# A change to a kernel

A Trainium2 kernel in raw Bass. Each change is traced through the code before it is run; then its result is given, and at the end why.

## The inputs

From the reference program:

~~~python
D_MODEL = 1024
BATCH = 1
SEQ = 1024
DEPTH = 2
N_A_LAYERS = DEPTH // 2
N_B_LAYERS = DEPTH - N_A_LAYERS
PLE_DIM = 256
CONV_WIDTH = 31
CONV_EXPAND = 2
CONV_CH = CONV_EXPAND * D_MODEL
HEAD_DIM = 64
N_HEADS = D_MODEL // HEAD_DIM
ATTN_WIDTH = N_HEADS * HEAD_DIM
DILATION_GROUPS = ((128, 1), (512, 4), (2048, 16))
N_GROUPS = len(DILATION_GROUPS)
ROPE_THETA = 500000.0
ROPE_DIM = HEAD_DIM // 4
EPS = 1e-6
NEG_INF = -1e30
kernel_name = "yoco_conformer_dilated_hybrid"
_drawn_inputs = setup_inputs
def setup_inputs(seed: int = 0) -> dict:
    key = jax.random.key(seed)
    ks = jax.random.split(key, 20)
    f32 = jnp.float32
    def nrm(k, shape, fan_in):
        return jax.random.normal(k, shape, f32) * (fan_in ** -0.5)
    def gain(k, shape):
        return 1.0 + 0.02 * jax.random.normal(k, shape, f32)
    return {
        "x": jax.random.normal(ks[0], (BATCH, SEQ, D_MODEL), f32),
        "p": jax.random.normal(ks[1], (DEPTH, BATCH, SEQ, PLE_DIM), f32),
        "norm_g": gain(ks[2], (DEPTH, D_MODEL)),
        "w_in_a": nrm(ks[3], (N_A_LAYERS, D_MODEL, 3 * CONV_CH), D_MODEL),
        "conv_w": nrm(ks[4], (N_A_LAYERS, CONV_WIDTH, CONV_CH), CONV_WIDTH),
        "conv_b": 0.02 * jax.random.normal(ks[5], (N_A_LAYERS, CONV_CH), f32),
        "ln_g": gain(ks[6], (N_A_LAYERS, CONV_CH)),
        "ln_b": 0.02 * jax.random.normal(ks[7], (N_A_LAYERS, CONV_CH), f32),
        "w_out_a": nrm(ks[8], (N_A_LAYERS, CONV_CH, D_MODEL), CONV_CH),
        "kv_norm_g": gain(ks[9], (D_MODEL,)),
        "w_kv": nrm(ks[10], (D_MODEL, 2 * ATTN_WIDTH), D_MODEL),
        "k_norm_g": gain(ks[11], (HEAD_DIM,)),
        "w_in_b": nrm(ks[12], (N_B_LAYERS, D_MODEL, (N_GROUPS + 1) * ATTN_WIDTH), D_MODEL),
        "q_norm_g": gain(ks[13], (N_B_LAYERS, N_GROUPS, HEAD_DIM)),
        "w_out_b": nrm(ks[14], (N_B_LAYERS, ATTN_WIDTH, D_MODEL), ATTN_WIDTH),
        "ple_norm_g": gain(ks[15], (DEPTH, D_MODEL)),
        "w_ple_gate": nrm(ks[16], (DEPTH, D_MODEL, D_MODEL), D_MODEL),
        "w_ple_proj": nrm(ks[17], (DEPTH, PLE_DIM, D_MODEL), PLE_DIM),
    }
def setup_inputs(seed=0):
    import zlib
    import numpy as np
    out = dict(_drawn_inputs(seed))
    spreads = {}
    factors = {'norm_g': 6.3,
     'conv_b': 4.745,
     'ln_g': 8.0,
     'ln_b': 8.0,
     'kv_norm_g': 8.0,
     'k_norm_g': 8.0,
     'q_norm_g': 8.0,
     'ple_norm_g': 8.0}
    for name, (base, spread) in spreads.items():
        noise = np.random.default_rng([zlib.crc32(name.encode()), seed]).standard_normal(out[name].shape)
        drawn = base * np.exp(spread * noise) if base else spread * noise
        out[name] = __import__('jax').numpy.asarray(drawn.astype(out[name].dtype))
    for name, factor in factors.items():
        out[name] = (out[name] * factor).astype(out[name].dtype)
    return out
~~~

## The kernel

This version passes the check below. Parts that the changes do not touch are left out, as marked.

~~~python
from contextlib import ExitStack
import numpy as np
import concourse.bass as bass
from concourse import mybir
F32 = mybir.dt.float32
F32R = mybir.dt.float32r
BF16 = mybir.dt.bfloat16
ALU = mybir.AluOpType
ACT = mybir.ActivationFunctionType
AX = mybir.AxisListType
P = 128
D = 1024
S = 1024
CH = 2 * D
TAPS = 31
HEAD = 64
ROPE = HEAD // 4
PLE = 256
GROUPS = 3
EPS = 1e-6
HALF = 512
KT = D // P
CT = CH // P
PK = PLE // P
PAIRS = KT
# ... lines 26 to 33 left out
B_K = B_V + KT
B_QG = B_K + KT
# ... lines 36 to 42 left out
V_CB = V_KV + KT
V_LNG = V_CB + CT
V_LNB = V_LNG + CT
V_KG = V_LNB + CT
V_QG = V_KG + 1
V_CW = V_QG + GROUPS
VECS = V_CW + CT * TAPS
RES = 4
QB = S // HALF
SPAN = 128
STEPS = [(b, hh, r) for b in range(QB) for hh in range(2) for r in range(RES)]
# ... lines 54 to 58 left out
def build(nc, xT, pT, vecs_in, w_in, cs_in, ident_in, blk_in, hind_in, mask_in, out):
# ... lines 60 to 62 left out
    o_dram = nc.dram_tensor("o_dram", (KT * P, S), F32, kind="Internal").ap()
    h_dram = nc.dram_tensor("h_dram", (P, KT * S), F32, kind="Internal").ap()
    with ExitStack() as ctx:
        KB = 1024
# ... lines 67 to 73 left out
        H_AT, U_AT, Y_AT, W_AT, T_AT = 0, 32 * KB, 96 * KB, 160 * KB, 184 * KB
# ... lines 75 to 77 left out
        YR = at("YR", [P, CT, S], F32R, Y_AT)
# ... lines 79 to 86 left out
        ident = at("ident", [P, P], F32, t); t += 512
        ident_b = at("ident_b", [P, P], BF16, t); t += 256
        hind = at("hind", [P, 2], F32, t); t += 32
        eps_d = at("eps_d", [P, 2], F32, t); t += 32
        stat = at("stat", [P, 96], F32, t); t += 384
# ... lines 92 to 99 left out
        part = at("part", [P, 2, S], F32, H_AT + 16 * KB + 256)
# ... lines 101 to 103 left out
        sg = at("sg", [P, 2, S], F32, T2 + 6 * KB)
        otok = at("otok", [P, QB * RES, P], F32, T2 + 14 * KB)
        small = at("small", [P, 16], F32, T2 + 18 * KB)
        lsum = at("lsum", [P, 2], F32, T2 + 18 * KB + 64)
        cos = at("cos", [P, S], F32, H_AT)
        sin = at("sin", [P, S], F32, H_AT + 4 * KB)
        raw_g = at("raw_g", [P, S], F32, H_AT + 8 * KB)
        sqr = at("sqr", [P, S], F32, H_AT + 12 * KB)
        r_k = at("r_k", [P, S], F32, H_AT + 16 * KB)
        shuf = at("shuf", [P, S], F32, H_AT + 20 * KB)
        roped = at("roped", [P, S], F32, H_AT + 24 * KB)
        obuf = at("obuf", [P, S], F32, H_AT + 28 * KB)
# ... lines 116 to 118 left out
        qbuf = at("qbuf", [P, 2, GROUPS, S], F32, U_AT + 24 * KB)
# ... lines 120 to 122 left out
        psum = ctx.enter_context(nc.psum_tensor("psum", [P, 8 * HALF], F32))
        G = [psum[:, 0:S], psum[:, S:2 * S]]
# ... lines 125 to 127 left out
        SC = psum[:, 2 * HALF:5 * HALF]
        PT = psum[:, 5 * HALF:7 * HALF]
        MISC = psum[:, 7 * HALF:8 * HALF]
        def sem(name):
            return ctx.enter_context(nc.semaphore(name))
        w_raw_in = [sem(f"w_raw_in{s}") for s in range(2)]
        w_hi_done = sem("w_hi_done")
        w_split = sem("w_split")
        zero_set = sem("zero_set")
        gemm_done = sem("gemm_done")
        c_vecs, c_x, c_misc, c_ones = sem("c_vecs"), sem("c_x"), sem("c_misc"), sem("c_ones")
        n_sq, n_root, n_rec, n_tmp, n_hi, n_lo = (sem(s) for s in ("n_sq", "n_root", "n_rec", "n_tmp", "n_hi", "n_lo"))
        stat0 = sem("stat0")
        sig_ready, glu_ready, conv_step, y_ready = (sem(s) for s in ("sig_ready", "glu_ready", "conv_step", "y_ready"))
        z_ready, z_stored, sq_ready, stat_ready = (sem(s) for s in ("z_ready", "z_stored", "sq_ready", "stat_ready"))
        sums_zero, part_first, prod_ready, part_add, sum_add, sq_add, x_back = (
            sem(s) for s in ("sums_zero", "part_first", "prod_ready", "part_add", "sum_add", "sq_add", "x_back"))
        glu_pad, mean_copied, conv_odd = sem("glu_pad"), sem("mean_copied"), sem("conv_odd")
        ln_step, ln_root, ln_rec = sem("ln_step"), sem("ln_root"), sem("ln_rec")
        z_back = [sem("z_back0"), sem("z_back1")]
        y_cent, y_norm, y_silu, yz_ready, yz_hi, yz_lo = (sem(s) for s in ("y_cent", "y_norm", "y_silu", "yz_ready", "yz_hi", "yz_lo"))
        h_mix, h_sq, h_stat = sem("h_mix"), sem("h_sq"), sem("h_stat")
        p_in, p_hi, p_lo, proj_done, pp_ready = (sem(s) for s in ("p_in", "p_hi", "p_lo", "proj_done", "pp_ready"))
        gate_sig, gate_mul, h_gate, g_sq, g_stat = (sem(s) for s in ("gate_sig", "gate_mul", "h_gate", "g_sq", "g_stat"))
        v_ready, h_stored, rope_in = (sem(s) for s in ("v_ready", "h_stored", "rope_in"))
# ... lines 153 to 161 stand in the diff
        sc_ready, sc_max, m_chain, p_ready, p_sum = (sem(s) for s in ("sc_ready", "sc_max", "m_chain", "p_ready", "p_sum"))
        pt_ready, pt_copied, o_ready, l_chain, o_tok = (sem(s) for s in ("pt_ready", "pt_copied", "o_ready", "l_chain", "o_tok"))
        ot_ready, o_gated, o_stored = sem("ot_ready"), sem("o_gated"), sem("o_stored")
        o_back, h_back, o_hi, o_lo = sem("o_back"), sem("h_back"), sem("o_hi"), sem("o_lo")
        out_done = sem("out_done")
        block = ctx.enter_context(nc.Block())
        @block.sync
        def _(sp):
            def load(n, s):
                sp.dma_start(W_raw[:, s, :], w_in[bass.ds(n * P, P), :]).then_inc(w_raw_in[s], 16)
# ... lines 172 to 179 left out
        def _(pool):
            def split(n, j, s, reuse):
                pool.wait_ge(w_raw_in[s], (j + 1) * 16)
                if reuse:
                    pool.wait_ge(gemm_done, n - 1)
                pool.tensor_tensor(zero[:, 1:2], zero[:, 0:1], zero[:, 0:1], ALU.add)
# ... lines 186 to 197 left out
            def add_products(c, par, lo, hi):
                for k in range(lo, hi):
# ... lines 200 to 204 left out
                    pool.tensor_tensor(part[:, par, :], part[:, par, :], prod[:, k % 2, :],
                                       ALU.add).then_inc(part_add, 1)
# ... lines 207 to 244 left out
        def _(pe):
            def block_gemm(n, slot, acc, hi, lo, tiles, start=True, stop=True, ready=None):
                pe.wait_ge(w_split, n + 1)
                last = None
                for i, (wk, xk) in enumerate(tiles):
                    if ready is not None:
                        pe.wait_ge(ready[0], ready[1] + i + 1)
                    cols = slice(wk * P, wk * P + P)
                    parts = ((W_hi, hi), (W_hi, lo), (W_lo, hi))
                    for j, (w, x) in enumerate(parts):
                        for h in range(2):
                            half = slice(h * HALF, h * HALF + HALF)
                            last = pe.matmul(acc[:, half], w[:, slot, cols], x[:, xk, half],
                                             start=start and i == 0 and j == 0,
                                             stop=stop and i == len(tiles) - 1 and j == 2)
                return last
            full = [(k, k) for k in range(KT)]
            U_hi, U_lo = U[:, 0:KT, :], U[:, KT:2 * KT, :]
            Y_hi, Y_lo = YR[:, 0:KT, :], YR[:, KT:2 * KT, :]
            def add_stat(lhsT, squares, acc, start, stop, signal):
                for h in range(2):
                    half = slice(h * HALF, h * HALF + HALF)
                    last = pe.matmul(acc[:, half], lhsT, squares[:, half], start=start, stop=stop,
# ... lines 268 to 317 left out
            def ple(layer, b_proj, b_gate, with_stat):
                done, root = layer * KT, 8 * (1 if layer == 0 else 4)
                for m in range(KT):
# ... lines 321 to 326 left out
                    last = block_gemm(b_proj + m // 4, m // 4, G[m % 2], YR[:, PK:2 * PK, :],
# ... lines 328 to 332 left out
                def gate(m, par, lead):
                    if lead:
                        pe.wait_ge(pp_ready, done + KT - 1 + par)
                    else:
                        pe.wait_ge(gate_sig, m + (done - 1))
                    block_gemm(m + b_gate, par, G[par], U_hi, U_lo, full,
                               ready=(n_lo, root) if lead and par == 0 else None).then_inc(gemm_done, 1)
# ... lines 340 to 351 left out
            def value(m, par, lead):
# ... lines 353 to 356 left out
                block_gemm(m + B_V, par, G[par], U_hi, U_lo, full,
                           ready=(n_lo, 16) if lead and par == 0 else None).then_inc(gemm_done, 1)
# ... lines 359 to 366 left out
            def key(m, par, lead):
# ... lines 368 to 371 left out
                block_gemm(m + B_K, par, G[par], U_hi, U_lo, full).then_inc(gemm_done, 1)
            pe.wait_ge(c_misc, 48)
            pe.wait_ge(c_ones, 5)
            key(0, 0, True)
            key(1, 1, True)
            key_stat(1)
            with pe.Fori(1, KT // 2) as i:
                for u in range(2):
                    key(i * 2 + u, u, False)
                    pe.wait_ge(k_root, i * 2 + (u - 1))
# ... lines 382 to 400 stand in the diff
                    for r in range(RES):
                        col = (b * RES + r) * 8 + g
                        last = pe.matmul(MISC[:, col:col + 5:4],
# ... lines 404 to 423 stand in the diff
                kt = kpair[rows, par, :]
                q = [qbuf[rows, par, g, b * HALF + r:b * HALF + HALF:RES] for g in range(GROUPS)]
                near = NEAR if b else HALF
                pieces = [(0, 0, HALF)] + ([(0, HALF, NEAR)] if b else [])
                last = None
                for g, lo, hi in pieces:
                    k0 = b * HALF - (SPAN if b else 0)
# ... lines 431 to 436 left out
                for g, col, m0 in ((1, C1, RES * NEAR), (2, C2, RES * NEAR + FAR)):
                    pe.matmul(SC[:, col:col + n], q[g], kt[:, r:r + RES * n - (RES - 1):RES],
                              start=True, stop=False, skip_group_check=True)
                    m1 = m0 + FAR - n
                    last = pe.matmul(SC[:, col:col + n], ident_b[:, :], masks[:, m1:m1 + n],
                                     start=False, stop=True, skip_group_check=True)
                last.then_inc(sc_ready, 1)
            def key_tiles(b):
                return (NEAR if b else HALF) // P, (2 if b else 1)
            def turn_probs(s):
                b, hh, r = STEPS[s]
                nn, nf = key_tiles(b)
                cols = [k * P for k in range(nn)] + [C1 + k * P for k in range(nf)]
                for j, col in enumerate(cols):
                    last = pe.transpose(PT[:, j * P:j * P + P], prob[:, s % 2, col:col + P], ident[:, :])
                last.then_inc(pt_ready, 1)
            def weigh_values(s):
                b, hh, r = STEPS[s]
                nn, nf = key_tiles(b)
                k0 = (3 if b else 0)
                tiles = [k0 + k for k in range(nn)] + [KT + k * RES + r for k in range(nf)]
                for j, tile in enumerate(tiles):
                    last = pe.matmul(MISC[:, 0:HEAD], probT[:, s % 2, j * P:j * P + P],
                                     vtok[:, tile, hh * HEAD:hh * HEAD + HEAD],
# ... lines 461 to 515 stand in the diff
                if g:
# ... lines 517 to 523 stand in the diff
            with pe.Fori(1, PAIRS // 2 - 1) as i:
                for u in range(2):
# ... lines 526 to 531 stand in the diff
                block_gemm(m + B_OUTB, par, G[par], U_hi, U_lo, full,
                           ready=(o_lo, 0) if lead and par == 0 else None).then_inc(gemm_done, 1)
            pe.wait_ge(o_gated, 2 * PAIRS)
            out_b(0, 0, True)
            out_b(1, 1, True)
            feature_stat(KT + 1, GLU[:, :], h_stat, True, False, h_sq)
            with pe.Fori(1, KT // 2) as i:
                for u in range(2):
# ... lines 540 to 544 left out
        def _(act):
# ... lines 546 to 549 left out
            act.dma_start(ident[:, :], ident_in).then_inc(c_misc, 16)
# ... lines 551 to 553 left out
            def root(signal, src=STAT, dst=R):
                act.activation(dst[:, :], src, ACT.Sqrt, bias=eps_d[:, 0:1]).then_inc(signal, 1)
# ... lines 556 to 564 left out
            def side_products(c, par, warm):
# ... lines 566 to 568 left out
                act.activation(part[:, par, :], glu[:, par, 0:S], ACT.Identity, scale=vec(c * TAPS + V_CW),
                               bias=vec(c + V_CB)).then_inc(part_first, 1)
                for k in range(1, SIDE):
                    if k > 2:
                        act.wait_ge(part_add, c * (SIDE - 1) + (k - 2))
                    elif not (isinstance(c, int) and c == 0):
                        act.wait_ge(part_add, c * (SIDE - 1) + (k - 2))
                    act.activation(prod[:, k % 2, :], glu[:, par, k:k + S], ACT.Copy,
                                   scale=vec(c * TAPS + (V_CW + k))).then_inc(prod_ready, 1)
            def vec(col):
                return vecs[:, col:col + 1] if isinstance(col, int) else vecs[:, bass.ds(col, 1)]
# ... lines 580 to 622 left out
            def ln_silu(c):
                act.wait_ge(y_norm, c + 1)
                act.activation(Y[:, c, :], Y[:, c, :], ACT.Silu, scale=vecs[:, V_LNG + c:V_LNG + c + 1] if isinstance(c, int) else vecs[:, bass.ds(c + V_LNG, 1)],
                               bias=vecs[:, V_LNB + c:V_LNB + c + 1] if isinstance(c, int) else vecs[:, bass.ds(c + V_LNB, 1)]).then_inc(y_silu, 1)
# ... lines 627 to 648 left out
            def ple(layer, instance, with_stat):
                done = layer * KT
# ... lines 651 to 690 left out
            def value(m, j, par, first):
# ... lines 692 to 694 left out
                act.activation(v_buf[par][:, :], G[par], ACT.Copy).then_inc(v_ready, 1)
                act.wait_ge(v_ready, m + 1)
                act.dma_start(v_dram[bass.ds(m * P, P), :], v_buf[par][:, :]).then_inc(v_stored[par], 16)
# ... lines 698 to 703 left out
            act.dma_start(cos[:, :], cs_in[0]).then_inc(rope_in, 16)
            act.dma_start(sin[:, :], cs_in[1]).then_inc(rope_in, 16)
            def key(m, par, first):
                act.wait_ge(gemm_done, m + (B_K + 1))
                if not first:
                    act.wait_ge(k_chain, m * 4 - 3)
                act.activation(raw_g[:, :], G[par], ACT.Copy, scale=vecs[:, V_KG:V_KG + 1]).then_inc(k_gain, 1)
                if not first:
                    act.wait_ge(k_stat, m)
                act.activation(sqr[:, :], G[par], ACT.Square).then_inc(k_sq, 1)
# ... lines 714 to 717 left out
            def key_store(m):
                act.wait_ge(k_ready, m + 1)
                act.dma_start(k_dram[bass.ds(m * P, P), :], roped[:, :]).then_inc(k_stored, 16)
# ... lines 721 to 731 left out
            act.wait_ge(gemm_done, B_QG)
            act.dma_start(masks[:, :], mask_in).then_inc(mask_in_s, 16)
            def load_pair(pair, par):
                act.dma_start(kpair[:, par, :], k_dram[bass.ds(pair * P, P), :]).then_inc(kv_in[par], 16)
                act.dma_start(vpair[:, par, :], v_dram[bass.ds(pair * P, P), :]).then_inc(kv_in[par], 16)
            load_pair(0, 0)
            load_pair(1, 1)
            def query(pair, g, first):
                act.wait_ge(gemm_done, pair * 4 + (B_QG + g + 1))
                if not first:
                    act.wait_ge(q_chain, pair * 9 + (3 * g - 1))
# ... lines 743 to 757 stand in the diff
                nn, nf = (NEAR, FAR) if b else (HALF, SPAN)
                tile = b * RES + r
                for g, col, n in ((0, 0, nn), (1, C1, nf), (2, C2, nf)):
                    at_ = par * 48 + tile * 6 + hh * 3 + g
                    dst = col if g < 2 else C1 + FAR
                    ins = act.activation(prob[:, s % 2, dst:dst + n], SC[:, col:col + n], ACT.Exp,
                                         bias=small[:, 4:5], scale=stat[:, at_:at_ + 1],
                                         accum_out=small[:, 8 + g:9 + g])
                ins.then_inc(p_ready, 1)
            def copy_turned(pair, s):
                b, hh, r = STEPS[s]
                n = (NEAR + FAR) if b else (HALF + SPAN)
                act.wait_ge(pt_ready, pair * 16 + (s + 1))
# ... lines 771 to 804 stand in the diff
                act.dma_start(Y[:, k, :], o_dram[k * P:k * P + P, :]).then_inc(o_back, 16)
            act.dma_start(H[:, :, :].rearrange("p k s -> p (k s)"), h_dram).then_inc(h_back, 16)
            act.wait_ge(o_back, KT * 16)
            with act.Fori(0, KT) as k:
                act.activation(U[:, k, :], Y[:, k, :], ACT.Copy).then_inc(o_hi, 1)
            stream_squares(1)
            ple(1, 4, False)
            act.wait_ge(out_done, KT * 16)
        @block.vector
        def _(dve):
            dve.memset(ones_d[:, :], 1.0 / D).then_inc(c_ones, 1)
            dve.memset(ones_c[:, :], 1.0 / CH).then_inc(c_ones, 1)
            dve.memset(eps_d[:, 0:1], EPS).then_inc(c_ones, 1)
            dve.memset(eps_d[:, 1:2], EPS * HEAD).then_inc(c_ones, 1)
            dve.wait_ge(c_vecs, 16)
            dve.wait_ge(c_ones, 4)
            def vec(col):
                return vecs[:, col:col + 1] if isinstance(col, int) else vecs[:, bass.ds(col, 1)]
            def norm(instance, roots, gain, hi, lo, recip=True):
                if recip:
                    dve.wait_ge(n_root, roots)
                    dve.reciprocal(R[:, :], R[:, :]).then_inc(n_rec, 1)
# ... lines 827 to 830 left out
                def scaled(k, scratch):
                    dve.scalar_tensor_tensor(out=scratch[:, :], in0=H[:, k, :], scalar=vec(k + gain), in1=R[:, :],
                                             op0=ALU.mult, op1=ALU.mult).then_inc(n_tmp, 1)
# ... lines 834 to 851 left out
            def gate_linear(c, par, warm):
                dve.wait_ge(gemm_done, c * 3 + 1)
# ... lines 854 to 927 left out
            def residual(layer, n0, per):
                if layer == 0:
                    dve.wait_ge(x_back, 16)
                with dve.Fori(0, KT // 2) as i:
                    for u in range(2):
                        dve.wait_ge(gemm_done, i * (2 * per) + (n0 + (u + 1) * per))
                        dve.tensor_tensor(H[:, i * 2 + u, :], H[:, i * 2 + u, :], G[u], ALU.add).then_inc(h_mix, 1)
            def ple(layer, instance):
                done = layer * KT
# ... lines 937 to 941 left out
                def gate(m, first):
                    dve.wait_ge(gate_sig, m + (done + 1))
                    if not first:
                        dve.wait_ge(h_gate, m + done)
                    dve.tensor_tensor(TMP[:, :], SIG[:, :], Y[:, m + KT, :], ALU.mult).then_inc(gate_mul, 1)
                    dve.wait_ge(gate_mul, m + (done + 1))
                    dve.tensor_tensor(H[:, m, :], H[:, m, :], TMP[:, :], ALU.add).then_inc(h_gate, 1)
# ... lines 949 to 955 left out
            turn = list(range(ROPE // 2, ROPE)) + list(range(ROPE // 2)) + list(range(ROPE, 32))
            def key(m, first):
                dve.wait_ge(k_root, m + 1)
                dve.wait_ge(k_gain, m + 1)
                dve.reciprocal(r_k[:, :], r_k[:, :]).then_inc(k_rec, 1)
# ... lines 961 to 963 left out
                dve.tensor_tensor(raw_g2[:, :], raw_g[:, :], r_k[:, :], ALU.mult).then_inc(k_chain, 1)
# ... lines 965 to 967 left out
                dve.tensor_tensor(roped[:, :], raw_g2[:, :], cos[:, :], ALU.mult).then_inc(k_chain, 1)
                dve.stream_shuffle(shuf[:, :], raw_g2[:, :], turn).then_inc(k_chain, 1)
                dve.wait_ge(k_chain, m * 4 + 3)
                dve.tensor_tensor(shuf[:, :], shuf[:, :], sin[:, :], ALU.mult).then_inc(k_chain, 1)
                dve.wait_ge(k_chain, m * 4 + 4)
                dve.tensor_tensor(roped[:, :], roped[:, :], shuf[:, :], ALU.add).then_inc(k_ready, 1)
            raw_g2 = obuf
            dve.wait_ge(c_misc, 48)
            dve.tensor_copy(ident_b[:, :], ident[:, :]).then_inc(c_ones, 1)
            dve.wait_ge(rope_in, 32)
# ... lines 978 to 1002 stand in the diff
                dve.wait_ge(sc_ready, pair * 16 + (s + 1))
                if s > 0 or not first:
                    dve.wait_ge(p_ready, pair * 16 + s)
                nn, nf = (NEAR, FAR) if b else (HALF, SPAN)
                dve.tensor_reduce(small[:, 0:1], SC[:, 0:nn], AX.X, ALU.max).then_inc(m_chain, 1)
                far = SC[:, C1:C1 + 2 * (C2 - C1)].rearrange("p (g n) -> p g n", g=2)[:, :, 0:nf]
                dve.tensor_reduce(small[:, 1:3], far, AX.X, ALU.max).then_inc(m_chain, 1)
                dve.wait_ge(m_chain, pair * 48 + (3 * s + 2))
                at_ = par * 48 + (b * RES + r) * 6 + hh * 3
# ... lines 1012 to 1021 stand in the diff
                dve.wait_ge(l_chain, pair * 32 + (2 * s + 1))
                dve.reciprocal(lsum[:, s % 2:s % 2 + 1], lsum[:, s % 2:s % 2 + 1]).then_inc(l_chain, 1)
            def output(pair, s):
                b, hh, r = STEPS[s]
                dve.wait_ge(o_ready, pair * 16 + (s + 1))
                dve.wait_ge(l_chain, pair * 32 + (2 * s + 2))
                dve.tensor_scalar(otok[:, b * RES + r, hh * HEAD:hh * HEAD + HEAD], MISC[:, 0:HEAD],
                                  lsum[:, s % 2:s % 2 + 1], None, ALU.mult).then_inc(o_tok, 1)
            def gated(pair, par, b, first):
                dve.wait_ge(ot_ready, pair * 2 + (b + 1))
                if b == 0 and not first:
                    dve.wait_ge(o_stored, pair * 16)
                half = slice(b * HALF, b * HALF + HALF)
# ... lines 1035 to 1062 stand in the diff
                for u in range(2):
# ... lines 1064 to 1069 stand in the diff
            dve.wait_ge(h_back, 16)
            residual(1, B_OUTB, 1)
            ple(1, 4)
def ARENA_BASE(nc, size):
    return nc.sbuf_base - size
def kernel(x, p, norm_g, w_in_a, conv_w, conv_b, ln_g, ln_b, w_out_a, kv_norm_g, w_kv, k_norm_g,
           w_in_b, q_norm_g, w_out_b, ple_norm_g, w_ple_gate, w_ple_proj):
    import ml_dtypes
# ... lines 1078 to 1080 left out
    def cols(w, n0):
        return w[:, n0:n0 + P].reshape(-1, P, P).transpose(1, 0, 2).reshape(P, -1)
    def proj_blocks(w):
        return [np.concatenate([cols(w, (4 * j + m) * P) for m in range(4)], axis=1) for j in range(2)]
# ... lines 1085 to 1090 left out
    for c in range(CT):
        blocks += [cols(wa, part * CH + c * P) for part in range(3)]
    for m in range(KT):
        blocks += [cols(woa[0:D], m * P), cols(woa[D:CH], m * P)]
    blocks += proj_blocks(w_ple_proj[0])
    blocks += [cols(w_ple_gate[0], m * P) for m in range(KT)]
    blocks += [cols(w_kv, D + m * P) for m in range(KT)]
    blocks += [cols(w_kv, m * P) for m in range(KT)]
    for i in range(PAIRS):
        blocks += [cols(wb, g * D + i * P) for g in range(4)]
    blocks += [cols(wob, m * P) for m in range(KT)]
    blocks += proj_blocks(w_ple_proj[1])
    blocks += [cols(w_ple_gate[1], m * P) for m in range(KT)]
    w_all = np.concatenate(blocks, axis=0)
    def tiles(v):
        return v.reshape(-1, P).T
    vecs = np.concatenate([
        tiles(norm_g), tiles(ple_norm_g), tiles(kv_norm_g), tiles(conv_b), tiles(ln_g), tiles(ln_b),
# ... lines 1109 to 1115 left out
    for head in range(2):
        for part in range(2):
            rows = slice(head * HEAD + part * half, head * HEAD + (part + 1) * half)
            cs[0, rows] = np.cos(ang).T
            cs[1, rows] = (np.sin(ang) if part else -np.sin(ang)).T
    ident = np.eye(P, dtype=f)
# ... lines 1122 to 1146 left out
~~~

## The check

Each version is built for the chip and then run in the instruction-level simulator with its race detector on. The run must end, and the outputs must be finite and agree with the reference within bounds. A version can fail by a data race, a semaphore race, a deadlock, NaN or inf, wrong values, a read of memory that it has not written, or a refusal by the build. The simulator fills memory that was never written with NaN and refuses most reads of bytes that still belong to an earlier tile.

## Change 1, to the kernel above

~~~diff
--- before.py
+++ after.py
@@ -153,9 +153,9 @@
         v_stored = [sem("v_stored0"), sem("v_stored1")]
         k_gain, k_sq, k_stat, k_root, k_rec, k_chain, k_ready, k_stored = (
             sem(s) for s in ("k_gain", "k_sq", "k_stat", "k_root", "k_rec", "k_chain", "k_ready", "k_stored"))
-        q_gain, q_sq, q_stat, q_root, q_rec, q_chain, q_ready = (
-            sem(s) for s in ("q_gain", "q_sq", "q_stat", "q_root", "q_rec", "q_chain", "q_ready"))
-        gate_ready = sem("gate_ready")
+        q_gain, q_sq, q_stat, q_kept, q_root, q_rec, q_chain, q_ready = (
+            sem(s) for s in ("q_gain", "q_sq", "q_stat", "q_kept", "q_root", "q_rec", "q_chain", "q_ready"))
+        gate_exp, gate_chain, gate_ready = sem("gate_exp"), sem("gate_chain"), sem("gate_ready")
         kv_in = [sem("kv_in0"), sem("kv_in1")]
         mask_in_s = sem("mask_in_s")
         v_turned, v_tok = sem("v_turned"), sem("v_tok")
@@ -382,19 +382,17 @@
                     key_stat(i * 2 + u)
             pe.wait_ge(k_root, KT - 1)
             key_stat(KT)
-            def project(pair, g, steps):
-                n = pair * 4 + (B_QG + g)
-                for part in steps:
-                    if part == 0:
-                        pe.wait_ge(q_sq, q_evac_before(pair, g))
-                        if g == 0:
-                            pe.wait_ge(gate_ready, pair) if not isinstance(pair, int) or pair > 0 else None
-                    tiles = [(k, k) for k in range(2 * part, 2 * part + 2)]
-                    last = block_gemm(n, g % 2, G[0], Y_hi, Y_lo, tiles, start=part == 0, stop=part == 3)
-                    if part == 3:
-                        last.then_inc(gemm_done, 1)
-            def q_evac_before(pair, g):
-                return pair * GROUPS + g
+            def project(pair, g, part):
+                if part == 0:
+                    if g:
+                        pe.wait_ge(q_sq, pair * GROUPS + g)
+                    elif not (isinstance(pair, int) and pair == 0):
+                        pe.wait_ge(gate_ready, pair)
+                tiles = [(k, k) for k in range(2 * part, 2 * part + 2)]
+                last = block_gemm(pair * 4 + (B_QG + g), g % 2, G[0], Y_hi, Y_lo, tiles,
+                                  start=part == 0, stop=part == 3)
+                if part == 3:
+                    last.then_inc(gemm_done, 1)
             def query_stats(pair, g):
                 pe.wait_ge(q_sq, pair * GROUPS + (g + 1))
                 for b in range(QB):
@@ -404,20 +402,16 @@
                                          sqr[:, b * HALF + r:b * HALF + HALF:RES], hind[:, :],
                                          start=True, stop=True, skip_group_check=True)
                 last.then_inc(q_stat, 1)
-            def turn_values(pair, par):
+            def turn_values(pair, par, rnd):
                 vt = vpair[:, par, :]
-                for rnd in range(4):
-                    bank = PT[:, (rnd % 2) * HALF:(rnd % 2) * HALF + HALF]
-                    if rnd >= 2:
-                        pe.wait_ge(v_tok, pair * 4 + (rnd - 1))
-                    for k in range(4):
-                        if rnd < 2:
-                            src = vt[:, (rnd * 4 + k) * P:(rnd * 4 + k + 1) * P]
-                        else:
-                            b = rnd - 2
-                            src = vt[:, b * HALF + k:b * HALF + HALF:RES]
-                        last = pe.transpose(bank[:, k * P:k * P + P], src, ident[:, :])
-                    last.then_inc(v_turned, 1)
+                bank = (PT[:, 0:HALF], PT[:, HALF:2 * HALF], MISC, PT[:, 0:HALF])[rnd]
+                for k in range(4):
+                    if rnd < 2:
+                        src = vt[:, (rnd * 4 + k) * P:(rnd * 4 + k + 1) * P]
+                    else:
+                        src = vt[:, (rnd - 2) * HALF + k:(rnd - 2) * HALF + HALF:RES]
+                    last = pe.transpose(bank[:, k * P:k * P + P], src, ident[:, :])
+                last.then_inc(v_turned, 1)
             def scores(pair, par, s):
                 b, hh, r = STEPS[s]
                 rows = slice(hh * HEAD, hh * HEAD + HEAD)
@@ -461,55 +455,72 @@
                                      start=j == 0, stop=j == len(tiles) - 1)
                 last.then_inc(o_ready, 1)
             def turn_output(pair, b):
-                pe.wait_ge(o_tok, pair * 16 + (b + 1) * 8)
                 for r in range(RES):
                     last = pe.transpose(MISC[:, r:HALF:RES], otok[:, b * RES + r, :], ident[:, :])
                 last.then_inc(ot_ready, 1)
             def attend(pair, par, first, project_next):
-                pe.wait_ge(kv_in[par], (pair + (2 - par)) * 16)
-                if not first:
-                    pe.wait_ge(pt_copied, pair * 16)
-                turn_values(pair, par)
-                pe.wait_ge(v_tok, pair * 4 + 4)
-                pe.wait_ge(q_ready, pair * GROUPS + GROUPS)
+                done = pair * 16
                 for s in range(16):
-                    b, hh, r = STEPS[s]
+                    if s == 0:
+                        pe.wait_ge(kv_in[par], (pair + (2 - par)) * 16)
+                        pe.wait_ge(q_ready, pair * GROUPS + GROUPS)
                     if s > 0 or not first:
-                        pe.wait_ge(p_ready, pair * 16 + s)
+                        pe.wait_ge(p_ready, done + s)
                     scores(pair, par, s)
-                    if s > 0:
-                        pe.wait_ge(p_sum, pair * 16 + s)
-                        if s > 1:
-                            pe.wait_ge(pt_copied, pair * 16 + (s - 1))
-                        turn_probs(s - 1)
-                    if project_next:
-                        project(pair + 1, s // 4, [s % 4])
-                    if s > 0:
-                        pe.wait_ge(pt_copied, pair * 16 + s)
-                        misc_free(pair, s - 1, first)
-                        weigh_values(s - 1)
-                    if project_next and s % 4 == 0 and s > 0:
-                        pe.wait_ge(o_tok, pair * 16 + s)
-                        query_stats_in(pair + 1, s // 4 - 1)
-                    if s == 8:
+                    if s == 2:
+                        if not first:
+                            pe.wait_ge(v_tok, pair * 4 + 3)
+                            turn_output(pair - 1, 1)
+                            pe.wait_ge(o_gated, pair * 2)
+                        pe.wait_ge(v_tok, pair * 4 + 4)
+                    if s >= 2 or not first:
+                        pe.wait_ge(pt_copied, done + (s - 1))
+                        if s - 2 > 0 or not first:
+                            pe.wait_ge(o_tok, done + (s - 2))
+                        if s == 11:
+                            pe.wait_ge(o_gated, pair * 2 + 1)
+                        if project_next and s in (6, 10, 14):
+                            pe.wait_ge(q_kept, pair * GROUPS + (GROUPS + (s - 2) // 4))
+                        weigh_values((s - 2) % 16)
+                    if s == 1:
+                        if not first:
+                            pe.wait_ge(pt_copied, done)
+                        turn_values(pair, par, 0)
+                        turn_values(pair, par, 1)
+                        if not first:
+                            pe.wait_ge(o_tok, done)
+                        turn_values(pair, par, 2)
+                        if project_next:
+                            project(pair + 1, 0, 1)
+                        pe.wait_ge(v_tok, pair * 4 + 1)
+                        turn_values(pair, par, 3)
+                        pe.wait_ge(v_tok, pair * 4 + 4)
+                    if s >= 1 or not first:
+                        pe.wait_ge(p_sum, done + s)
+                        if s > 1 or not first:
+                            pe.wait_ge(pt_copied, done + (s - 1))
+                        turn_probs((s - 1) % 16)
+                    if s == 10:
+                        pe.wait_ge(o_tok, done + 8)
+                        pe.wait_ge(o_tok, done + 9)
                         turn_output(pair, 0)
-                pe.wait_ge(p_sum, pair * 16 + 16)
-                pe.wait_ge(pt_copied, pair * 16 + 15)
+                    if project_next and s != 1:
+                        project(pair + 1, s // 4, s % 4)
+                    if project_next and s in (5, 9, 13):
+                        pe.wait_ge(o_tok, done + (s - 1))
+                        query_stats(pair + 1, (s - 5) // 4)
+            def finish_attention(pair):
+                done = pair * 16
+                pe.wait_ge(o_tok, done + 14)
+                weigh_values(14)
+                pe.wait_ge(p_sum, done + 16)
+                pe.wait_ge(pt_copied, done + 15)
                 turn_probs(15)
-                pe.wait_ge(pt_copied, pair * 16 + 16)
-                misc_free(pair, 15, first)
+                pe.wait_ge(pt_copied, done + 16)
+                pe.wait_ge(o_tok, done + 15)
                 weigh_values(15)
+                pe.wait_ge(o_tok, done + 16)
                 turn_output(pair, 1)
-            def misc_free(pair, s, first):
-                if s > 0:
-                    pe.wait_ge(o_tok, pair * 16 + s)
-                elif not first:
-                    pe.wait_ge(o_gated, pair * 2)
-                if s == 8:
-                    pe.wait_ge(o_gated, pair * 2 + 1)
-            def query_stats_in(pair, g):
-                query_stats(pair, g)
-                pe.wait_ge(q_root, pair * GROUPS + (g + 1))
             pe.wait_ge(k_sq, KT)
             pe.wait_ge(n_lo, 32)
             for g in range(4):
@@ -517,7 +528,9 @@
                     pe.wait_ge(q_sq, g)
                 block_gemm(B_QG + g, g % 2, G[0], Y_hi, Y_lo, full).then_inc(gemm_done, 1)
                 if g < GROUPS:
-                    query_stats_in(0, g)
+                    if g:
+                        pe.wait_ge(q_kept, g)
+                    query_stats(0, g)
             pe.wait_ge(mask_in_s, 16)
             attend(0, 0, True, True)
             attend(1, 1, False, True)
@@ -526,6 +539,7 @@
                     attend(i * 2 + u, u, False, True)
             attend(PAIRS - 2, 0, False, True)
             attend(PAIRS - 1, 1, False, False)
+            finish_attention(PAIRS - 1)
             def out_b(m, par, lead):
                 if not lead:
                     pe.wait_ge(h_mix, m + (KT - 1))
@@ -743,15 +757,13 @@
                     act.wait_ge(q_stat, pair * GROUPS + g)
                 act.activation(raw_g[:, :], G[0], ACT.Copy, scale=vecs[:, V_QG + g:V_QG + g + 1]).then_inc(q_gain, 1)
                 act.activation(sqr[:, :], G[0], ACT.Square).then_inc(q_sq, 1)
-            def query_root(pair, par, g):
-                act.wait_ge(q_stat, pair * GROUPS + (g + 1))
-                cols = stat[:, par * 48:par * 48 + 48].rearrange("p (t h g) -> p t h g", h=2, g=GROUPS)
-                src = MISC[:, 0:64].rearrange("p (t h g) -> p t h g", h=2, g=4)
-                act.activation(cols[:, :, :, g], src[:, :, :, g], ACT.Sqrt,
-                               bias=eps_d[:, 1:2]).then_inc(q_root, 1)
-            def gate_silu(pair, par):
+            def query_root(pair, par):
+                act.wait_ge(q_kept, pair * GROUPS + GROUPS)
+                cols = stat[:, par * 48:par * 48 + 48]
+                act.activation(cols, cols, ACT.Sqrt, bias=eps_d[:, 1:2]).then_inc(q_root, 1)
+            def gate_part(pair, par):
                 act.wait_ge(gemm_done, pair * 4 + (B_QG + 4))
-                act.activation(sg[:, par, :], G[0], ACT.Silu).then_inc(gate_ready, 1)
+                act.activation(sg[:, par, :], G[0], ACT.Exp, scale=-1.0).then_inc(gate_exp, 1)
             def exps(pair, par, s):
                 b, hh, r = STEPS[s]
                 act.wait_ge(sc_max, pair * 16 + (s + 1))
@@ -771,34 +783,38 @@
                 act.activation(probT[:, s % 2, 0:n], PT[:, 0:n], ACT.Copy).then_inc(pt_copied, 1)
             for g in range(GROUPS):
                 query(0, g, g == 0)
-                query_root(0, 0, g)
-            gate_silu(0, 0)
+            query_root(0, 0)
+            gate_part(0, 0)
             act.wait_ge(mask_in_s, 16)
-            def attend(pair, par, project_next, load_next):
+            def attend(pair, par, first, project_next, load_next):
                 for s in range(16):
                     exps(pair, par, s)
                     if s > 0:
                         copy_turned(pair, s - 1)
-                    if project_next:
-                        if s % 4 == 3 and s < 15:
-                            query(pair + 1, s // 4, False)
-                        if s % 4 == 0 and s > 0:
-                            query_root(pair + 1, 1 - par, s // 4 - 1)
+                    elif not first:
+                        copy_turned(pair - 1, 15)
+                    if project_next and s in (4, 8, 12):
+                        query(pair + 1, s // 4 - 1, False)
+                    if s == 5 and not first:
+                        act.wait_ge(o_gated, pair * 2)
+                        act.dma_start(o_dram[bass.ds((pair - 1) * P, P), :], obuf[:, :]).then_inc(o_stored, 16)
+                        if load_next:
+                            load_pair(pair + 1, 1 - par)
+                if project_next:
+                    gate_part(pair + 1, 1 - par)
+                    query_root(pair + 1, 1 - par)
+            def finish_attention(pair):
                 copy_turned(pair, 15)
-                if project_next:
-                    gate_silu(pair + 1, 1 - par)
-                for b in range(QB):
-                    act.wait_ge(o_gated, pair * 2 + (b + 1))
+                act.wait_ge(o_gated, pair * 2 + 2)
                 act.dma_start(o_dram[bass.ds(pair * P, P), :], obuf[:, :]).then_inc(o_stored, 16)
-                if load_next:
-                    load_pair(pair + 2, par)
-            attend(0, 0, True, True)
-            attend(1, 1, True, True)
+            attend(0, 0, True, True, True)
+            attend(1, 1, False, True, True)
             with act.Fori(1, PAIRS // 2 - 1) as i:
                 for u in range(2):
-                    attend(i * 2 + u, u, True, True)
-            attend(PAIRS - 2, 0, True, False)
-            attend(PAIRS - 1, 1, False, False)
+                    attend(i * 2 + u, u, False, True, True)
+            attend(PAIRS - 2, 0, False, True, True)
+            attend(PAIRS - 1, 1, False, False, False)
+            finish_attention(PAIRS - 1)
             act.wait_ge(o_stored, PAIRS * 16)
             act.wait_ge(gemm_done, B_OUTB)
             for k in range(KT):
@@ -978,25 +994,41 @@
             key(0, True)
             with dve.Fori(1, KT) as m:
                 key(m, False)
-            def query(pair, par, g, first):
-                dve.wait_ge(q_gain, pair * GROUPS + (g + 1))
+            def query(pair, par, g, part, first):
                 q = qbuf[:, par, g, :]
-                if not first:
-                    dve.wait_ge(q_ready, pair * GROUPS + g)
-                dve.tensor_tensor(q, raw_g[:, :], cos[:, :], ALU.mult).then_inc(q_chain, 1)
-                dve.stream_shuffle(shuf[:, :], raw_g[:, :], turn).then_inc(q_chain, 1)
-                dve.wait_ge(q_chain, pair * 9 + (3 * g + 2))
-                dve.tensor_tensor(shuf[:, :], shuf[:, :], sin[:, :], ALU.mult).then_inc(q_chain, 1)
-                dve.wait_ge(q_chain, pair * 9 + (3 * g + 3))
-                dve.tensor_tensor(q, q, shuf[:, :], ALU.add).then_inc(q_ready, 1)
+                if part == 0:
+                    dve.wait_ge(q_gain, pair * GROUPS + (g + 1))
+                    if not first:
+                        dve.wait_ge(q_ready, pair * GROUPS + g)
+                    dve.tensor_tensor(q, raw_g[:, :], cos[:, :], ALU.mult).then_inc(q_chain, 1)
+                elif part == 1:
+                    dve.stream_shuffle(shuf[:, :], raw_g[:, :], turn).then_inc(q_chain, 1)
+                elif part == 2:
+                    dve.wait_ge(q_chain, pair * 9 + (3 * g + 2))
+                    dve.tensor_tensor(shuf[:, :], shuf[:, :], sin[:, :], ALU.mult).then_inc(q_chain, 1)
+                else:
+                    dve.wait_ge(q_chain, pair * 9 + (3 * g + 3))
+                    dve.tensor_tensor(q, q, shuf[:, :], ALU.add).then_inc(q_ready, 1)
+            def keep_stats(pair, par, g):
+                dve.wait_ge(q_stat, pair * GROUPS + (g + 1))
+                cols = stat[:, par * 48:par * 48 + 48].rearrange("p (t h g) -> p t h g", h=2, g=GROUPS)
+                src = MISC[:, 0:64].rearrange("p (t h g) -> p t h g", h=2, g=4)
+                dve.tensor_copy(cols[:, :, :, g], src[:, :, :, g]).then_inc(q_kept, 1)
+            def gate_rest(pair, par):
+                dve.wait_ge(gate_exp, pair + 1)
+                dve.tensor_scalar(sg[:, par, :], sg[:, par, :], 1.0, None, ALU.add).then_inc(gate_chain, 1)
+                dve.wait_ge(gate_chain, pair * 2 + 1)
+                dve.reciprocal(sg[:, par, :], sg[:, par, :]).then_inc(gate_chain, 1)
+                dve.wait_ge(gate_chain, pair * 2 + 2)
+                dve.tensor_tensor(sg[:, par, :], G[0], sg[:, par, :], ALU.mult).then_inc(gate_ready, 1)
             def query_scale(pair, par):
-                dve.wait_ge(q_root, pair * GROUPS + GROUPS)
+                dve.wait_ge(q_root, pair + 1)
                 cols = stat[:, par * 48:par * 48 + 48]
                 dve.reciprocal(cols, cols).then_inc(q_rec, 1)
             def values(pair):
                 for rnd in range(4):
                     dve.wait_ge(v_turned, pair * 4 + (rnd + 1))
-                    bank = PT[:, (rnd % 2) * HALF:(rnd % 2) * HALF + HALF]
+                    bank = (PT[:, 0:HALF], PT[:, HALF:2 * HALF], MISC, PT[:, 0:HALF])[rnd]
                     dve.tensor_copy(vtok[:, 4 * rnd:4 * rnd + 4, :].rearrange("p t n -> p (t n)"), bank).then_inc(v_tok, 1)
             def maxima(pair, par, s, first):
                 b, hh, r = STEPS[s]
@@ -1012,10 +1044,12 @@
                 dve.tensor_tensor(small[:, 0:3], small[:, 0:3], stat[:, at_:at_ + 3], ALU.mult).then_inc(m_chain, 1)
                 dve.wait_ge(m_chain, pair * 48 + (3 * s + 3))
                 dve.tensor_reduce(small[:, 4:5], small[:, 0:3], AX.X, ALU.max, negate=True).then_inc(sc_max, 1)
-            def add_far(pair, s):
+            def add_far(pair, s, first):
                 b, hh, r = STEPS[s]
                 nf = FAR if b else SPAN
                 dve.wait_ge(p_ready, pair * 16 + (s + 1))
+                if s > 1 or not first:
+                    dve.wait_ge(o_tok, pair * 16 + (s - 1))
                 dve.tensor_reduce(lsum[:, s % 2:s % 2 + 1], small[:, 8:11], AX.X, ALU.add).then_inc(l_chain, 1)
                 dve.tensor_tensor(prob[:, s % 2, C1:C1 + nf], prob[:, s % 2, C1:C1 + nf],
                                   prob[:, s % 2, C1 + FAR:C1 + FAR + nf], ALU.add).then_inc(p_sum, 1)
@@ -1035,28 +1069,38 @@
                 dve.tensor_tensor(obuf[:, half], MISC, sg[:, par, half], ALU.mult).then_inc(o_gated, 1)
             dve.wait_ge(k_stored, KT * 16)
             for g in range(GROUPS):
-                query(0, 0, g, g == 0)
+                for q_part in range(4):
+                    query(0, 0, g, q_part, g == 0)
+                keep_stats(0, 0, g)
             query_scale(0, 0)
+            gate_rest(0, 0)
             dve.wait_ge(q_rec, 1)
-            dve.wait_ge(gate_ready, 1)
             def attend(pair, par, first, project_next):
-                values(pair)
-                if not first:
-                    dve.wait_ge(gate_ready, pair + 1)
                 for s in range(16):
                     maxima(pair, par, s, first)
-                    if s > 0:
-                        output(pair, s - 1)
-                    add_far(pair, s)
-                    if s == 8:
+                    if s == 2 and not first:
+                        gated(pair - 1, 1 - par, 1, False)
+                    if s >= 2:
+                        output(pair, s - 2)
+                    elif not first:
+                        output(pair - 1, 14 + s)
+                    add_far(pair, s, first)
+                    if s == 1:
+                        values(pair)
+                    if s == 10:
                         gated(pair, par, 0, first)
-                    if project_next and s % 4 == 0 and s > 0:
-                        query(pair + 1, 1 - par, s // 4 - 1, False)
-                output(pair, 15)
-                gated(pair, par, 1, first)
+                    if project_next and s >= 4:
+                        query(pair + 1, 1 - par, s // 4 - 1, s % 4, False)
+                    if project_next and s in (5, 9, 13):
+                        keep_stats(pair + 1, 1 - par, (s - 5) // 4)
                 if project_next:
+                    gate_rest(pair + 1, 1 - par)
                     query_scale(pair + 1, 1 - par)
                     dve.wait_ge(q_rec, pair + 2)
+            def finish_attention(pair, par):
+                output(pair, 14)
+                output(pair, 15)
+                gated(pair, par, 1, False)
             attend(0, 0, True, True)
             attend(1, 1, False, True)
             with dve.Fori(1, PAIRS // 2 - 1) as i:
@@ -1064,6 +1108,7 @@
                     attend(i * 2 + u, u, False, True)
             attend(PAIRS - 2, 0, False, True)
             attend(PAIRS - 1, 1, False, False)
+            finish_attention(PAIRS - 1, 1)
             with dve.Fori(0, KT) as k:
                 dve.wait_ge(o_hi, k + 1)
                 dve.tensor_tensor(U[:, k + KT, :], Y[:, k, :], U[:, k, :].bitcast(F32), ALU.subtract).then_inc(o_lo, 1)
~~~

### Trace

1. Hunks in order.
- Semaphores: `q_kept`, `gate_exp`, `gate_chain` added.
- PE `project(pair, g, part)`: G[0] (banks 0-1), waits `q_sq` or `gate_ready`.
- PE `turn_values`: one round per call, banks 5, 6, 7, 5.
- PE `attend`: weighing lags scores by two steps, and the last steps of a pair move into the next one. `finish_attention` is new; `misc_free` and `query_stats_in` go.
- PE start-up: `q_kept` replaces `q_root`.
- ACT: one `query_root` per pair, `gate_part` (Exp) for the Silu, store and load at s = 5, `finish_attention`.
- DVE: `query` in four parts, `keep_stats` reading MISC (bank 7), `gate_rest`, a new `o_tok` wait in `add_far`, reordered `attend`, `finish_attention`.

2. Start-up. PE runs g = 0..3. `query_stats(0, g)` waits `q_kept` g, raised by DVE `keep_stats(0, 0, g-1)`. ACT `query_root` waits `q_kept` 3, then `gate_part` waits `gemm_done` B_QG+4, whose GEMM waits `q_sq` 3. DVE `query_scale` waits `q_root` 1, then `gate_rest` waits `gate_exp` 1. These waits form no cycle.

3. Gate arithmetic. exp(-x), plus 1, reciprocal, times G[0] gives x·sigmoid(x). Could exp overflow? Gate values have a spread near 6.3 (norm gain 6.3, weights of unit fan-in), so a value of -88 is far outside. The three DVE ops are chained by `gate_chain` 2p+1 and 2p+2, and the last has only G[0] in PSUM. This is finite and legal.

4. G[0] reuse. Could `project(pair+1, 0, 0)` overwrite the gate while DVE reads it? It waits `gate_ready` pair+1, which is the `gate_rest(pair)` increment. For g = 1..3, `q_sq` 3(pair+1)+g covers both ACT reads. Part 1 of g = 0 is issued inside s = 1, and `s != 1` skips the duplicate. The G[0] writes are ordered.

5. sg reuse. `gate_part(pair+1, 1-par)` overwrites what `gated(pair-1, 1-par, 1)` read at DVE s = 2. ACT has passed `act.wait_ge(o_gated, pair * 2)` at s = 5. For pair 0 nothing has used slot 1. Pair 7's DVE write followed by the DVE read in `gated` has waits between them, on `q_rec` 8 and later `m_chain` values, from later instructions of the FIFO VectorE queue.

6. Bank 7, middle trip. At s = 5 PE waits `o_tok` done+4 (`output` 3), then runs `query_stats`. At s = 6 it waits `q_kept` 3·pair+4 before `weigh_values(4)`. At s = 10 it weighs 8, waits `o_tok` done+9, and runs `turn_output(pair, 0)`; s = 11 waits `o_gated` 2·pair+1. At s = 13/14 the pattern of 5/6 repeats with `q_kept` 3·pair+6. Every PE write follows the last DVE read.

7. Pair boundary, pair 1 (done = 16). s = 0: `weigh_values(14)` waits `pt_copied` 15 and `o_tok` 14; then `turn_probs(15)` waits `p_sum` 16. ACT s = 0 runs `copy_turned(0, 15)`. s = 1: weigh 15 waits `pt_copied` 16 and `o_tok` 15; turns 0 and 1 go to banks 5 and 6; `o_tok` 16 precedes turn 2 in bank 7; `v_tok` 5 precedes turn 3 in bank 5. DVE reaches `values(1)` after `add_far(1, 1)`, which needs `p_ready` 18 from ACT `exps(1)`, and that needs no later PE work. s = 2: `v_tok` 7, `turn_output(0, 1)`, `o_gated` 2, then weigh 0. The chain runs through.

8. vtok, otok and lsum. DVE `values` overwrites vtok after `output(pair-1, 15)` waited `o_ready` for the last weighing. `turn_output(pair-1, 1)` reads tiles 4-7, while `output(pair, 0)` writes tile 0. `lsum[s % 2]` is rewritten after `o_tok` done+s-1, the reader of step s-2. vtok and lsum are closed by those waits.

9. Query hand-off. ACT `query(pair+1, 0)` at s = 4 needs part 3 of the projection, issued at PE s = 3. PE `project(pair+1, 1, 0)` at s = 4 needs that query's `q_sq`; the earlier `copy_turned(pair, 3)` needs `turn_probs(3)`, which PE issues before that project. No cycle exists here.

10. Loads and stores. `load_pair(pair+1, 1-par)` runs in attends 1..6, giving pairs 2..7. Pair 2 waits 4·16 = 64 on `kv_in[0]`, four DMAs of 16. `gated(pair, par, 0)` waits `o_stored` 16·pair, issued at ACT s = 5. The counts agree.

11. probT in the steady state. `copy_turned(s-1)` writes slot (s-1)%2 after `pt_ready`, which follows PE's weigh s-3. The reverse direction is `pe.wait_ge(pt_copied, done + (s - 1))` before `weigh_values((s - 2) % 16)`. So weighing step k requires `pt_copied` done+k+1, as in s = 0 of step 7 for k = 14.

12. The last pair. Pair 7 has done = 112. At s = 15 PE waits `pt_copied` 126, weighs 13, waits `p_sum` 127 and `pt_copied` 126, and issues `turn_probs(14)`. `finish_attention(7)` then runs `pe.wait_ge(o_tok, done + 14)` and `weigh_values(14)`. Weighing 14 reads `probT[:, 0, ...]`, written by ACT `copy_turned(7, 14)`, the increment to `pt_copied` 127. The wait `pe.wait_ge(pt_copied, done + 15)` stands after the weighing, before `turn_probs(15)`.

13. Does `o_tok` 126 imply copy 14? It comes from DVE `output(7, 13)`, which waits `o_ready` 126 (PE weigh 13) and `l_chain`. DVE before that ran `maxima(7, 15)`, waiting `sc_ready` 128 and `p_ready` 127. `p_ready` 127 is ACT `exps(14)`, which precedes copy 14 on the ACT queue. Copy 14 needs `pt_ready` 127 from `turn_probs(14)`, which PE issues after weigh 13. No member of that chain waits for the copy. `weigh_values` holds no wait. The Trainium skill's architecture overview says engines run in parallel and synchronize only through semaphores, so PE queue order does not order ACT's write.

14. The remaining finish lines: weigh 15 waits `pt_copied` 128 and `o_tok` 127, and `turn_output` waits `o_tok` 128. On DVE, `output` 14 and 15 and then `gated` match. Nothing there blocks.

15. Forecast: no deadlock was found before the tail, and the Exp-based gate stays finite. The fault met first is the unordered ACT write and PE read of `probT` slot 0 for step 14 of pair 7. It exists on every schedule, because no semaphore path joins the two; stale values would be a possible consequence behind it. The race detector should report it.

Verdict before the run: it fails with a data race (chance of passing: 4 in 100).

### Result

The version failed with a data race.

~~~text
RaceCondition: Single-core race (core 0)
WRITE(probT_92) without proper synchronization with prior op READ(probT_92) which is PE instruction #8716, but this WRITE is only synchronized with PE instructions through #8715.
Prior Instruction I-6525 :  PE Matmult wait:S[o_tok]>=126 out=[dt.float32@psum_set+3584:[[4096, 128], [1, 64]]] in=[dt.float32@vtok_89_set+448:[[2048, 128], [1, 64]], dt.float32@probT_92_set:[[1792, 128], [1, 128]]] start_tensor_calc=True stop_tensor_calc=False tile_size=(128, 128) tile_position=(0, 0) 
Current Instruction I-8767 : ACT Activation wait:S[pt_ready]>=127 out=[dt.float32@probT_92_set:[[1792, 128], [1, 896]]] in=[dt.float32@psum_set+2560:[[4096, 128], [1, 896]], 0, 1, 0] func=ActivationFunctionType.Copy  update:S[pt_copied]++1
~~~

## Trying a fix

Steps 12 and 13 found this. The matmul with `o_tok` >= 126 is the first of `weigh_values(14)` for pair 7; the ACT write with `pt_ready` >= 127 is `copy_turned(7, 14)`, into slot 0 of `probT`. PE needs `pt_copied` 127 before that matmul, so the existing wait moves above it.

~~~diff
--- before.py
+++ after.py
@@ -512,8 +512,8 @@
             def finish_attention(pair):
                 done = pair * 16
+                pe.wait_ge(pt_copied, done + 15)
                 pe.wait_ge(o_tok, done + 14)
                 weigh_values(14)
                 pe.wait_ge(p_sum, done + 16)
-                pe.wait_ge(pt_copied, done + 15)
                 turn_probs(15)
                 pe.wait_ge(pt_copied, done + 16)
~~~

`pt_copied` 127 is raised by the copy of step 14, so its write precedes the matmul's read, and `turn_probs(15)` still stands behind the same wait. The copy needs only `turn_probs(14)` and `exps(7, 15)`, whose scores PE has already issued, so no cycle arises. Weighing 15 already waits for 128. No count or space changes. What remains is a fault that the first one hid in the output projection after the last pair or in the values. Chance of passing: 90 in 100.

The patched version passed the check.

The pass confirms that step 14's copy now precedes its weighing and that no further fault shows in the simulator; the patched version was not run on a chip. The patch cures the fault. It only moves the wait that `turn_probs(15)` needed anyway. The change otherwise stays whole, and the printed code shows no other place to mend.

## Why change 1 failed

The deciding rule, that engines synchronize only through semaphores, is stated in the Trainium skill's architecture overview. Before the change, `pe.wait_ge(pt_copied, pair * 16 + s)` stood before `weigh_values(s - 1)`, and a wait for `pair * 16 + 16` before `weigh_values(15)`. A chip would be exposed too: the matmul could read the slot's older contents, from step 12. The size of the error there was not measured.

The trace in hindsight. The forecast was right. Step 12 decided it by finding the `pt_copied` wait after `weigh_values(14)`, and step 13 by showing that `o_tok` does not imply the copy. The failing run reached the last pair's tail before any reported fault. The patched version's pass bears out, for the simulator and these inputs, the bank 7 order, the pair boundary and the gate arithmetic.

To carry over. When a software-pipelined loop is made to lag and its last steps move into a separate tail, compare each tail step's waits with those the loop gives the same step, here `pt_copied` done+k+1 before weighing step k. A wait that stands after the read it should protect does not order that read.
